# Transformer trunk layer: two FFNs around window and latent attention

A Trainium2 kernel in raw Bass, and a series of changes to it. Each change is traced through the code, then its result is given.

The kernel runs a feed-forward block, a mixing block of sliding-window and latent attention with gates, a second feed-forward block and a final norm. Weights stream into four `staged` slots, the scalar engine makes `w_hi` and the vector engine the remainder `w_lo` in two slots each, and the tensor engine multiplies into PSUM banks. Attention takes 48 steps, 16 for windows and 32 for latent heads: scores, masked maximum, exponentials, normalisation, transposes and value products, with `probs`, `probs_t` and the score and transpose banks alternating by step. Value products collect in `bank[O_BANK]`, bank 2, which the scalar engine empties with `read_output`, while filler pieces of other products run between the steps. All order across engines comes from explicit semaphores such as `t_read`, `pv_done`, `o_read`, `grp_ready` and `grp_read`.

## The inputs

The reference program's inputs, by name, type and shape:

~~~text
x: float32 [1, 512, 1024]
ffn1_norm: float32 [1, 1024]
ffn1_w1: float32 [1, 1024, 2816]
ffn1_w3: float32 [1, 1024, 2816]
ffn1_w2: float32 [1, 2816, 1024]
mix_norm: float32 [1, 1024]
w_in: float32 [1, 1024, 1952]
mla_q_norm: float32 [1, 384]
mla_w_uq: float32 [1, 384, 768]
mla_kv_norm: float32 [1, 256]
mla_w_ukv: float32 [1, 256, 1024]
rel_table: float32 [32, 16]
swa_sinks: float32 [1, 16]
w_gate: float32 [1, 1024, 2048]
w_o_mla: float32 [1, 512, 1024]
w_o_swa: float32 [1, 1024, 1024]
w_out: float32 [1, 1024, 1024]
ffn2_norm: float32 [1, 1024]
ffn2_w1: float32 [1, 1024, 2816]
ffn2_w3: float32 [1, 1024, 2816]
ffn2_w2: float32 [1, 2816, 1024]
final_norm: float32 [1024]
~~~

## The kernel

This version passes the check below. Parts that the changes do not touch are left out, as marked.

~~~python
import concourse.bass as bass
from concourse import mybir
from contextlib import ExitStack
import numpy as np
D, S, FF = 1024, 512, 2816
P = 128
KD = D // P
EPS = 1e-6
CHUNK = 64
NC = S // CHUNK
TT = S // P
NEG = -1e30
QR, KVR, ROPE, NOPE, VD = 384, 256, 32, 64, 64
MH = 8
SH, SKV, SD = 16, 2, 64
SG = SH // SKV
BUCKETS, MAX_DIST = 32, 128
BAND = 2 * CHUNK
NDIST = BAND + CHUNK - 1
PARTS = (8, 8, 6)
UNIT = 8 * P
STAGED, SPLIT = 4, 2
U_KS, U_VS, U_QS, U_LAT, U_KPE, U_UK, U_UV, U_UQ, U_GATE, U_OA, U_OB, U_OUT, U_MIX = (
    0, 1, 2, 10, 15, 16, 17, 18, 21, 37, 41, 49, 57)
G_QS, G_LAT, G_SUM, G_SPREAD, G_KPE, G_UK, G_UV, G_UQ, G_GATE, G_OA, G_OB, G_OUT, G_MIX = (
    2, (10, 11, 12, 14, 16), {"kv": 13, "q": 18}, {"kv": 15, "q": 23}, 17, 19, 24, 28, 36, 52, 60, 68, 76)
FFN_UNITS = 2 * sum(PARTS) + KD * len(PARTS)
MIX_U = MIX_G = FFN_UNITS
FFN2_U, FFN2_G = MIX_U + U_MIX, MIX_G + G_MIX
UNITS = FFN2_U + FFN_UNITS
W_STEPS, M_STEPS = NC * 2, MH * TT
STEPS = W_STEPS + M_STEPS
# ... lines 33 to 77 left out
def trunk_layer(nc, x_t, gains, ffn1_w1, ffn1_w3, ffn1_w2, ffn2_w1, ffn2_w3, ffn2_w2, w_in, w_kpe, w_uk,
# ... lines 79 to 81 left out
    ALU, ACT, AX = mybir.AluOpType, mybir.ActivationFunctionType, mybir.AxisListType
    bias_rows = nc.dram_tensor("bias_rows", [SH, CHUNK, NDIST], f32)
    with ExitStack() as ctx:
        def sb(name, shape, dt=f32, scope=ctx):
            return scope.enter_context(nc.sbuf_tensor(name, shape, dt))
        def sem(name):
            return ctx.enter_context(nc.semaphore(name))
# ... lines 89 to 137 left out
        bank = [ctx.enter_context(nc.psum_tensor(f"bank{b}", [P, S], f32)) for b in range(8)]
        O_BANK, S_BANK, T_BANK, RMS_BANK, SUM_BANK = 2, 4, 6, 6, 7
        def filler_bank(r):
            return bank[(3, 0, 1)[(r - G_LAT[0]) % 3]]
        staged_in = [sem(f"staged_in{n}") for n in range(STAGED)]
# ... lines 143 to 168 left out
        NORM_TILES = (KD, KD, KVR // P, QR // P, KD, KD)
# ... lines 170 to 175 left out
        LATENT = {"kv": (NORM_KV, (0, 1)), "q": (NORM_Q, (2, 3, 4))}
        PLAN = fillers()
        POOL_OUT = (6, 7)
        M_SCALE = float(NOPE + ROPE) ** -0.5
        FFNS = ((0, 0, 0, ffn1_w1, ffn1_w3, ffn1_w2), (FFN2_U, FFN2_G, sum(PARTS), ffn2_w1, ffn2_w3, ffn2_w2))
        def loop(eng, n, body, first=0, last=0):
            for i in range(first):
                body(i)
            if n - last - first == 1:
                body(first)
            elif n - last > first:
                with eng.Fori(first, n - last) as i:
                    body(i)
            for i in range(n - last, n):
                body(i)
# ... lines 191 to 197 left out
        def m_step(n):
            m = n - W_STEPS
            return m // (2 * TT) * 2 + m % 2, m // 2 % TT
        PAIR_END = {W_STEPS + 2 * TT * (pair + 1) - 1: pair for pair in range(MH // 2)}
        block = ctx.enter_context(nc.Block())
        @block.sync
        def _(sp):
            def load(src, u, i=0):
                wait_past(sp, lo_done, u - STAGED + 1 + 4 * i)
                cols = int(np.prod(src.shape[1:]))
                sp.dma_start(staged[:, u % STAGED, 0:cols], src).then_inc(staged_in[u % STAGED], 16)
            def ffn_loads(ub, w1, w3, w2):
                f0 = 0
                for nf in PARTS:
                    def up(i):
                        for j in range(2):
                            load(w1[f0 + 2 * i + j], ub + 2 * j, i)
                            if isinstance(i, int) and ub + i == 0 and j == 0:
                                sp.dma_start(x[:, 0, :], x_t[:, 0, :]).then_inc(x_in[0], 16)
                                sp.dma_start(x[:, 1, :], x_t[:, 1, :]).then_inc(x_in[1], 16)
                            load(w3[f0 + 2 * i + j], ub + 2 * j + 1, i)
                            if isinstance(i, int) and ub + i == 0 and j == 0:
                                for k in range(2, KD):
                                    sp.dma_start(x[:, k, :], x_t[:, k, :]).then_inc(x_in[k], 16)
                                for to, of in ((one, ones), (idn, ident), (rope_sb, rope), (mask_sb, mask),
                                               (sink, sinks)):
                                    sp.dma_start(to.ap(), of).then_inc(const_in, 16)
                    loop(sp, nf // 2, up, first=1 if ub == 0 else 0)
                    ub += 2 * nf
                    def down(i):
                        for j in range(4):
                            load(w2[4 * i + j, :, f0 * P:(f0 + nf) * P], ub + j, i)
                    loop(sp, KD // 4, down)
                    ub += KD
                    f0 += nf
            ffn_loads(0, ffn1_w1, ffn1_w3, ffn1_w2)
            sp.wait_ge(rows_out, 16)
            for half in range(2):
                for pair in range(SG // 2):
                    src = bass.AP(bias_rows, (2 * pair + half) * CHUNK * NDIST + CHUNK - 1,
                                  [[NDIST - 1, CHUNK], [SG * CHUNK * NDIST, SKV], [1, BAND]])
                    sp.dma_start(bias[half * CHUNK:(half + 1) * CHUNK, pair], src).then_inc(bias_in, 16)
            u = MIX_U
            for t in range(2):
                load(w_in[5 + t], u + U_KS + t)
            def tiles_of(w, first_unit):
                def body(i):
                    for j in range(4):
                        load(w[4 * i + j], MIX_U + first_unit + j, i)
                return body
            loop(sp, 2, tiles_of(w_in[7:7 + SG], U_QS))
            for t in range(5):
                load(w_in[t], u + U_LAT + t)
            load(w_kpe, u + U_KPE)
            load(w_uk, u + U_UK)
            load(w_uv, u + U_UV)
            for t in range(3):
                load(w_uq[t], u + U_UQ + t)
            loop(sp, 4, tiles_of(w_gate, U_GATE))
            loop(sp, 1, tiles_of(w_oa, U_OA))
            loop(sp, 2, tiles_of(w_ob, U_OB))
            loop(sp, 2, tiles_of(w_out, U_OUT))
            ffn_loads(FFN2_U, ffn2_w1, ffn2_w3, ffn2_w2)
            sends = ((dve_made, 1, 0, 1), (dve_made, 2, 1, 2), (pool_made, 1, 6, 7), (dve_made, 4, 2, 4),
                     (pool_made, 2, 7, 8), (dve_made, 6, 4, 6))
            for made, value, first, end in sends:
                sp.wait_ge(made, value)
                sp.dma_start(out[:, first:end, :], x[:, first:end, :]).then_inc(out_sent, 16)
            sp.wait_ge(out_sent, 16 * len(sends))
        @block.gpsimd
        def _(pool):
            def clear_acc(n):
                if n >= 2:
                    pool.wait_ge(*summed_at[n - 2])
                pool.memset(acc[:, n % 2, :], 0.0).then_inc(acc_clear, 1)
            def add_square(n, t, i=0):
                s = sq_base[n] + t
# ... lines 275 to 279 left out
            def root(n):
                if n in (NORM_KV, NORM_Q):
                    pool.wait_ge(grp_read, summed_at[n][1])
                else:
                    pool.wait_ge(var_ready, spread_at[n])
                pool.wait_ge(half_ready, 1)
                pool.tensor_tensor(rstd[:, :], var[:, :], minus_half[:, :], ALU.pow).then_inc(root_ready, 1)
            def ffn_program(fb, n, of, bring=None):
                root(of)
# ... lines 289 to 305 left out
            def send_bias_rows():
                pool.wait_ge(rel_copied, 1)
                src = rel_rows[:, :].unsqueeze(1).to_broadcast([SH, CHUNK, NDIST])
                pool.dma_start(bias_rows.ap(), src).then_inc(rows_out, 16)
            pool.memset(minus_half[:, :], -0.5).then_inc(half_ready, 1)
            clear_acc(NORM_X1)
            for t in range(KD):
# ... lines 313 to 323 left out
            def normalise(n):
                alone(swa_probs, n + 1)
                pool.wait_ge(swa_rden, n + 1)
                tiles = probs[:, n % 2, :].rearrange("p (t k) -> p t k", t=4)
                pool.tensor_tensor(tiles, tiles, rden[:, n % 2, :].unsqueeze(2).to_broadcast([P, 4, P]), ALU.mult)\
                    .then_inc(swa_probs, 1)
            def filler(kind, t, part):
                rope_rows = slice(NOPE, NOPE + ROPE)
                if kind == "latent" and part == 1:
                    n, first = (NORM_KV, 0) if t < 2 else (NORM_Q, 2)
                    alone(acc_done, sq_base[n] + t - first + 1)
                    add_square(n, t - first)
                elif kind == "sum":
                    alone(root_ready, LATENT[part][0] + 1)
                    root(LATENT[part][0])
                elif kind == "kpe" and part == 1:
                    alone(kpe_ready, 1)
                    pool.wait_ge(kpe_step, 2)
                    pool.tensor_tensor(km[rope_rows, 0, :], km[rope_rows, 0, :], rot[rope_rows, :], ALU.add)\
                        .then_inc(kpe_ready, 1)
                elif kind == "uq":
                    alone(q_ready, t + 1)
                    pool.wait_ge(grp_read, MIX_G + G_UQ + t + 1)
                    pool.tensor_tensor(qm[rope_rows, t, :], qm[rope_rows, t, :], rot[rope_rows, :], ALU.add)\
                        .then_inc(q_ready, 1)
# ... lines 349 to 369 left out
            for k in POOL_OUT:
                pool.tensor_tensor(x[:, k, :], x[:, k, :], rms[:, :], ALU.mult).then_inc(pool_made, 1)
        @block.scalar
        def _(act):
            act.wait_ge(half_ready, 1)
            nc.scalar.activation(corr[:, :], minus_half[:, :], ACT.Copy).then_inc(table_in, 1)
            act.dma_start(gain[:, :, 0], gains).then_inc(gain_in, 16)
            act.dma_start(hot[:, :], onehot).then_inc(rel_in, 16)
            act.dma_start(rel[:, :], rel_table).then_inc(rel_in, 16)
            def split_hi(u, i=0):
                if isinstance(i, int) and u + 4 * i >= UNITS:
                    return
                act.wait_ge(staged_in[u % STAGED], 16 * (u // STAGED + 1) + 16 * i)
                if u >= SPLIT:
                    act.wait_ge(grp_ready, groups_by(u - SPLIT) + 4 * i)
                else:
                    wait_past(act, grp_ready, u - SPLIT + 1 + 4 * i)
                nc.scalar.activation(w_hi[:, u % SPLIT, :], staged[:, u % STAGED, :], ACT.Copy).then_inc(hi_done, 1)
            def square(n, src, t, i=0):
                s = sq_base[n] + t
# ... lines 390 to 396 left out
            def up_tile(u, g, f, j, i):
# ... lines 398 to 401 left out
                act.wait_ge(grp_read, g + 2 + 4 * i)
                nc.scalar.activation(h_hi[:, 2 * i + j, :], hid[:, j, :], ACT.Copy).then_inc(h_hi_done, 1)
            def down_tiles(u, g, n, layer, i, final=False):
                for j in range(4):
                    split_hi(u + j + SPLIT, i)
                    if n is None:
                        continue
                    square_free(n, j, i)
                    act.wait_ge(grp_read, g + j + 1 + 4 * i)
                    if layer is not None:
                        scale_hi(layer, j, i)
                    square(n, x[:, 4 * i + j, :], j, i)
                    if n == NORM_OUT:
                        k = 4 * i + j
                        nc.scalar.activation(x[:, k, :], x[:, k, :], ACT.Copy, scale=gain[:, 3 * KD + k, :])\
                            .then_inc(out_scaled, 1)
            def ffn_program(u, g, fb, n, layer):
                for p, nf in enumerate(PARTS):
                    def up(i):
                        up_tile(u, g, fb, 0, i)
                        up_tile(u + 2, g + 2, fb + 1, 1, i)
                    if p == 0:
                        for j in range(3):
                            split_hi(u + j + SPLIT)
                        for j in range(2):
                            act.wait_ge(grp_read, g + 2 * j + 1)
                            nc.scalar.activation(silu[:, j, :], a_rms[:, j, :], ACT.Tanh, scale=0.5).then_inc(tanh_done, 1)
                            if j == 1:
                                split_hi(u + 3 + SPLIT)
                            act.wait_ge(grp_read, g + 2 * j + 2)
                            nc.scalar.activation(h_hi[:, j, :], hid[:, j, :], ACT.Copy).then_inc(h_hi_done, 1)
                        with act.Fori(1, nf // 2) as i:
                            up(i)
                    else:
                        loop(act, nf // 2, up)
                    u, g, fb = u + 2 * nf, g + 2 * nf, fb + nf
                    end = p == len(PARTS) - 1
                    loop(act, 2, lambda i: down_tiles(u, g, n if end else None, layer, i),
                         last=1 if u + KD == UNITS else 0)
                    u, g = u + KD, g + KD
            split_hi(0)
            act.wait_ge(gain_in, 16)
            for k in range(KD):
                act.wait_ge(x_in[k], 16)
                scale_hi(0, k)
                if k == 2:
                    split_hi(1)
                if k >= 2:
                    square_free(NORM_X1, k - 2)
                    square(NORM_X1, x[:, k - 2, :], k - 2)
            for k in (KD - 2, KD - 1):
                square_free(NORM_X1, k)
                square(NORM_X1, x[:, k, :], k)
            ffn_program(0, 0, 0, NORM_MIX, 1)
            u, g = MIX_U, MIX_G
            def exponentials(n):
                b = bank[S_BANK + n % 2]
                act.wait_ge(max_ready, n + 1)
                if n >= 2:
                    act.wait_ge(t_ready, n - 1)
                if n < W_STEPS:
                    nc.scalar.activation(sinkd[:, n % 2, :], sinkd[:, n % 2, :], ACT.Exp)
                    for t in range(4):
                        e = nc.scalar.activation(probs[:, n % 2, t * P:(t + 1) * P], b[:, t * P:(t + 1) * P], ACT.Exp,
                                                 bias=nmax[:, n % 2, t:t + 1], accum_out=den[:, n % 2, t:t + 1])
                    e.then_inc(exp_done, 1)
                else:
                    keys = query_keys(m_step(n)[1])
                    nc.scalar.activation(probs[:, n % 2, 0:keys], b[:, 0:keys], ACT.Exp, bias=nmax[:, n % 2, 0:1],
                                         scale=M_SCALE, accum_out=den[:, n % 2, 0:1]).then_inc(exp_done, 1)
            def read_transposed(n):
                cols = S if n < W_STEPS else query_keys(m_step(n)[1])
                act.wait_ge(t_ready, n + 1)
                if n >= 2:
                    act.wait_ge(pv_done, n - 1)
                nc.scalar.activation(probs_t[:, n % 2, 0:cols], bank[T_BANK + n % 2][:, 0:cols], ACT.Copy)\
                    .then_inc(t_read, 1)
            def read_output(n):
                if n < W_STEPS:
                    c, half = n // 2, n % 2
                    act.wait_ge(pv_done, n + 1)
                    nc.scalar.activation(qs[:, 2 * half:2 * half + 2, c, :, :],
                                         bank[O_BANK][:, half * 2 * P:(half + 1) * 2 * P]
                                         .rearrange("p (a b c) -> p a b c", a=2, b=2),
                                         ACT.Copy).then_inc(o_read, 1)
                elif n in PAIR_END:
                    pair = PAIR_END[n]
                    act.wait_ge(pv_done, n + 1)
                    nc.scalar.activation(qm[:, 2 * pair, :], bank[O_BANK][:, :], ACT.Copy)\
                        .then_inc(o_read, 1)
            def om_hi(pairs):
                for pair in pairs:
                    act.wait_ge(s_ready, STEPS)
                    act.wait_ge(o_read, W_STEPS + pair + 1)
                    nc.scalar.activation(om[:, 0, pair, :], qm[:, 2 * pair, :], ACT.Copy).then_inc(om_hi_done, 1)
            def filler(kind, t, part):
                if kind == "latent" and part == 1:
                    split_hi(u + U_LAT + t + SPLIT)
                    n, first = (NORM_KV, 0) if t < 2 else (NORM_Q, 2)
                    act.wait_ge(grp_read, g + G_LAT[t] + 1)
                    square_free(n, t - first)
                    square(n, lat[:, t, :], t - first)
                elif kind == "round":
                    act.wait_ge(grp_read, g + G_SPREAD[part] + 1)
                    for k in LATENT[part][1]:
                        nc.scalar.activation(lat_hi[:, k, :], lat[:, k, :], ACT.Copy).then_inc(lat_hi_done, 1)
                elif kind == "kpe" and part == 1:
                    split_hi(u + U_KPE + SPLIT)
                elif kind == "uk":
                    act.wait_ge(grp_read, g + G_UK + t)
                    act.wait_ge(grp_ready, g + G_UK + t + 1)
                    b = filler_bank(G_UK + t)
                    nc.scalar.activation(km[0:NOPE, 2 * t, :], b[0:NOPE, :], ACT.Copy)
                    nc.scalar.activation(km[0:NOPE, 2 * t + 1, :], b[NOPE:2 * NOPE, :], ACT.Copy).then_inc(grp_read, 1)
                    if t == 3:
                        split_hi(u + U_UK + SPLIT)
                elif kind == "uv":
                    act.wait_ge(grp_read, g + G_UV + t)
                    act.wait_ge(grp_ready, g + G_UV + t + 1)
                    nc.scalar.activation(vm[:, t, :], filler_bank(G_UV + t)[:, :], ACT.Copy).then_inc(grp_read, 1)
                    if t == 3:
                        split_hi(u + U_UV + SPLIT)
                elif kind == "uq":
                    act.wait_ge(grp_ready, g + G_UQ + t + 1)
                    nc.scalar.activation(qm[0:NOPE, t, :], filler_bank(G_UQ + t)[0:NOPE, :], ACT.Copy)\
                        .then_inc(q_nope, 1)
                    for w in range(U_UQ, U_GATE):
                        if groups_by(u + w) == g + G_UQ + t + 1:
                            split_hi(u + w + SPLIT)
                elif kind == "gate" and part == 1:
                    split_hi(u + U_GATE + t + SPLIT)
                    act.wait_ge(grp_read, g + G_GATE + t + 1)
                    nc.scalar.activation(gates[:, t // 2, t % 2, :], gates[:, t // 2, t % 2, :], ACT.Tanh,
                                         scale=0.5).then_inc(gate_tanh, 1)
            for w in range(U_LAT):
                if w == U_LAT - 1:
                    exponentials(0)
                split_hi(u + w + SPLIT)
                if w == 4:
                    act.wait_ge(vband_banked, 1)
                    for half in range(2):
                        nc.scalar.activation(vband[:, 4 * half:4 * half + 4, :].rearrange("p a b -> p (a b)"),
                                             bank[S_BANK + half][:, :], ACT.Copy).then_inc(vband_ready, 1)
            exponentials(1)
            for piece in PLAN[0]:
                filler(*piece)
            for n in range(STEPS):
                if n >= 1:
                    read_output(n - 1)
                read_transposed(n)
                if n + 2 < STEPS:
                    exponentials(n + 2)
                for piece in PLAN[n + 1]:
                    filler(*piece)
            om_hi(range(3))
            read_output(STEPS - 1)
            om_hi((3,))
            filler("gate", 2 * KD - 1, 1)
            def swa_hi(k):
                act.wait_ge(grp_ready, g + G_OA)
                nc.scalar.activation(xg_hi[:, k, :].rearrange("p (c q) -> p c q", c=NC), qs[:, k // 2, :, k % 2, :],
                                     ACT.Copy).then_inc(swa_hi_done, 1)
            for d in range(KD):
                swa_hi(d)
                if d % 2 == 1:
                    split_hi(u + U_OA + d // 2 + SPLIT)
            def ob_tiles(i):
                for j in range(4):
                    split_hi(u + U_OB + j + SPLIT, i)
                    act.wait_ge(sum_made, j + 1 + 4 * i)
                    nc.scalar.activation(summed[:, 4 * i + j, 0, :], gsum[:, j % 2, :], ACT.Copy)\
                        .then_inc(sum_hi_done, 1)
            loop(act, 2, ob_tiles)
            loop(act, 2, lambda i: down_tiles(u + U_OUT, g + G_OUT, NORM_X2, 2, i))
            ffn_program(FFN2_U, FFN2_G, sum(PARTS), NORM_OUT, None)
            act.wait_ge(rms_banked, spread_at[NORM_OUT])
            nc.scalar.activation(rms[:, :], bank[RMS_BANK][:, :], ACT.Copy).then_inc(rms_ready, 1)
        @block.vector
        def _(dve):
            def split_lo(u, i=0):
                if isinstance(i, int) and u + 4 * i >= UNITS:
                    return
                dve.wait_ge(hi_done, u + 1 + 4 * i)
                nc.vector.tensor_tensor(w_lo[:, u % SPLIT, :], staged[:, u % STAGED, :],
                                        w_hi[:, u % SPLIT, :].bitcast(f32), ALU.subtract).then_inc(lo_done, 1)
# ... lines 587 to 597 left out
            def rstd_columns(n):
# ... lines 599 to 605 left out
                if n == 0:
                    dve.wait_ge(table_in, 1)
                done(nc.vector.tensor_tensor(corr[:, :], rstd[:, :], rstd[:, :], ALU.mult))
                done(nc.vector.scalar_tensor_tensor(out=corr[:, :], in0=corr[:, :], scalar=-0.5, in1=var[:, :],
# ... lines 610 to 639 left out
            def down_tiles(u, g, factor, layer, i):
                for j in range(4):
                    k = 4 * i + j
                    dve.wait_ge(grp_ready, g + j + 1 + 4 * i)
                    nc.vector.scalar_tensor_tensor(out=x[:, k, :], in0=bank[(g + j) % 4][:, :], scalar=factor,
                                                   in1=x[:, k, :], op0=ALU.mult, op1=ALU.add).then_inc(grp_read, 1)
                    split_lo(u + j + SPLIT, i)
                    if layer is not None:
                        scale_lo(layer, j, i)
            def ffn_program(u, g, fb, layer, n, bring=None):
                for p, nf in enumerate(PARTS):
                    def up(i):
                        up_tile(u, g, fb, 0, i)
                        up_tile(u + 2, g + 2, fb + 1, 1, i)
# ... lines 654 to 688 left out
            steps = [0]
            def scores(n):
                b = bank[S_BANK + n % 2]
                def done(ins):
                    ins.then_inc(s_step, 1)
                    steps[0] += 1
                    dve.wait_ge(s_step, steps[0])
                dve.wait_ge(s_ready, n + 1)
                if n >= 2:
                    dve.wait_ge(exp_done, n - 1)
                if n < W_STEPS:
                    c, half = n // 2, n % 2
                    tiles = b[:, :].rearrange("p (t k) -> p t k", t=4)
                    done(nc.vector.tensor_tensor(b[:, :], b[:, :],
                                                 bias[:, 2 * half:2 * half + 2].rearrange("p a b c -> p (a b c)"),
                                                 ALU.add))
                    if c == 0:
                        done(nc.vector.memset(tiles[:, :, 0:CHUNK], NEG))
                    done(nc.vector.reduce_max(smax[:, n % 2, :], tiles, AX.X))
                    done(nc.vector.tensor_tensor(smax[:, n % 2, :], smax[:, n % 2, :], sink[:, half, :], ALU.max))
                    nc.vector.tensor_tensor(sinkd[:, n % 2, :], sink[:, half, :], smax[:, n % 2, :], ALU.subtract)
                    nc.vector.tensor_scalar(nmax[:, n % 2, :], smax[:, n % 2, :], -1.0, None, ALU.mult)\
                        .then_inc(max_ready, 1)
                else:
                    keys = query_keys(m_step(n)[1])
                    done(nc.vector.tensor_tensor(b[:, keys - P:keys], b[:, keys - P:keys], mask_sb[:, :], ALU.add))
                    done(nc.vector.reduce_max(smax[:, n % 2, 0:1], b[:, 0:keys], AX.X))
                    nc.vector.tensor_scalar(nmax[:, n % 2, 0:1], smax[:, n % 2, 0:1], -M_SCALE, None, ALU.mult)\
                        .then_inc(max_ready, 1)
# ... lines 718 to 736 left out
            def om_lo(pairs):
                for pair in pairs:
                    dve.wait_ge(om_hi_done, pair + 1)
                    nc.vector.tensor_tensor(om[:, 1, pair, :], qm[:, 2 * pair, :], om[:, 0, pair, :].bitcast(f32),
                                            ALU.subtract).then_inc(om_ready, 1)
            def filler(kind, t, part):
                if kind == "latent" and part == 1:
                    gg = g + G_LAT[t]
                    dve.wait_ge(grp_ready, gg + 1)
                    nc.vector.tensor_tensor(lat[:, t, :], filler_bank(G_LAT[t])[:, :], rms[:, :], ALU.mult).then_inc(grp_read, 1)
                    split_lo(u + U_LAT + t + SPLIT)
                elif kind == "sum":
# ... lines 749 to 752 left out
                elif kind == "spread":
                    n, tiles = LATENT[part]
                    gg = g + G_SPREAD[part]
                    dve.wait_ge(grp_ready, gg + 1)
                    dve.wait_ge(sq_done, sq_base[n + 1])
                    dve.wait_ge(grp_read, gg)
                    for k in tiles:
                        e = nc.vector.scalar_tensor_tensor(out=lat[:, k, :], in0=lat[:, k, :],
                                                           scalar=gain[:, 4 * KD + k, :],
                                                           in1=filler_bank(G_SPREAD[part])[:, :],
                                                           op0=ALU.mult, op1=ALU.mult)
                    e.then_inc(grp_read, 1)
                elif kind == "rest":
                    for k in LATENT[part][1]:
                        dve.wait_ge(lat_hi_done, k + 1)
                        nc.vector.tensor_tensor(lat_lo[:, k, :], lat[:, k, :], lat_hi[:, k, :].bitcast(f32),
                                                ALU.subtract).then_inc(lat_ready, 1)
                elif kind == "kpe" and part == 1:
                    gg = g + G_KPE
                    dve.wait_ge(grp_ready, gg + 1)
                    nc.vector.tensor_tensor(rot[0:2 * ROPE, :], filler_bank(G_KPE)[0:2 * ROPE, :], rms[0:2 * ROPE, :],
                                            ALU.mult).then_inc(grp_read, 1)
                    split_lo(u + U_KPE + SPLIT)
                    dve.wait_ge(grp_read, gg + 1)
                    nc.vector.tensor_tensor(km[NOPE:NOPE + ROPE, 0, :], rot[0:ROPE, :], rope_sb[0:ROPE, :], ALU.mult)\
                        .then_inc(kpe_step, 1)
                    nc.vector.tensor_tensor(rot[NOPE:NOPE + ROPE, :], rot[ROPE:2 * ROPE, :], rope_sb[ROPE:2 * ROPE, :],
                                            ALU.mult).then_inc(kpe_step, 1)
                elif kind == "uk":
                    if t == 3:
                        split_lo(u + U_UK + SPLIT)
                    dve.wait_ge(kpe_ready, 1)
                    for h in range(max(2 * t, 1), 2 * t + 2):
                        nc.vector.tensor_copy(km[NOPE:NOPE + ROPE, h, :], km[NOPE:NOPE + ROPE, 0, :])\
                            .then_inc(kpe_ready, 1)
                elif kind == "uv" and t == 3:
                    split_lo(u + U_UV + SPLIT)
                elif kind == "uq":
                    gg = g + G_UQ + t
                    b = filler_bank(G_UQ + t)
                    lo, hi = slice(NOPE, NOPE + ROPE), slice(NOPE + ROPE, P)
                    dve.wait_ge(grp_ready, gg + 1)
                    if t == 0:
                        dve.wait_ge(grp_read, gg)
                    nc.vector.tensor_tensor(qm[lo, t, :], b[lo, :], rope_sb[lo, :], ALU.mult)
                    if t >= 1:
                        dve.wait_ge(q_ready, t)
                    else:
                        dve.wait_ge(kpe_ready, 1)
                    dve.wait_ge(q_nope, t + 1)
                    nc.vector.tensor_tensor(rot[lo, :], b[hi, :], rope_sb[hi, :], ALU.mult).then_inc(grp_read, 1)
                    for w in range(U_UQ, U_GATE):
                        if groups_by(u + w) == gg + 1:
                            split_lo(u + w + SPLIT)
                elif kind == "gate" and part == 1:
                    gg = g + G_GATE + t
                    dve.wait_ge(grp_ready, gg + 1)
                    nc.vector.tensor_tensor(gates[:, t // 2, t % 2, :], filler_bank(G_GATE + t)[:, :], rms[:, :],
                                            ALU.mult)\
                        .then_inc(grp_read, 1)
                    split_lo(u + U_GATE + t + SPLIT)
            for w in range(U_LAT):
                if w == 0:
                    split_lo(u + SPLIT)
                    variance(NORM_MIX, bank[SUM_BANK], var_ready)
                    rstd_columns(NORM_MIX)
# ... lines 819 to 831 left out
                if w == U_LAT - 1:
                    dve.wait_ge(bias_in, 16 * SG)
                    scores(0)
                if w >= U_QS:
                    dve.wait_ge(grp_ready, g + w + 1)
                    t = w - U_QS
                    nc.vector.scalar_tensor_tensor(out=qs[:, t // 2, :, t % 2, :],
                                                   in0=bank[(g + w) % 4][:, :].rearrange("p (c q) -> p c q", c=NC),
                                                   scalar=float(SD) ** -0.5,
                                                   in1=rms[:, :].rearrange("p (c q) -> p c q", c=NC),
                                                   op0=ALU.mult, op1=ALU.mult).then_inc(grp_read, 1)
                    split_lo(u + w + SPLIT)
            normalise(0)
            scores(1)
            for piece in PLAN[0]:
                filler(*piece)
            for n in range(STEPS):
                if n + 1 < STEPS:
                    normalise(n + 1)
                if n + 2 < STEPS:
                    scores(n + 2)
                for piece in PLAN[n + 1]:
                    filler(*piece)
            om_lo(range(4))
            filler("gate", 2 * KD - 1, 1)
            for d in range(KD):
                dve.wait_ge(swa_hi_done, d + 1)
                nc.vector.tensor_tensor(xg_lo[:, d, :].rearrange("p (c q) -> p c q", c=NC), qs[:, d // 2, :, d % 2, :],
                                        xg_hi[:, d, :].bitcast(f32).rearrange("p (c q) -> p c q", c=NC),
                                        ALU.subtract).then_inc(swa_ready, 1)
                dve.wait_ge(gate_tanh, 2 * d + 1)
                dve.wait_ge(grp_ready, g + G_OA + d + 1)
                nc.vector.scalar_tensor_tensor(out=gates[:, d, 0, :], in0=gates[:, d, 0, :], scalar=1.0,
                                               in1=bank[(g + G_OA + d) % 4][:, :], op0=ALU.add, op1=ALU.mult)\
                    .then_inc(grp_read, 1)
                if d % 2 == 1:
                    split_lo(u + U_OA + d // 2 + SPLIT)
            def ob_tiles(i):
                for j in range(4):
                    k = 4 * i + j
                    split_lo(u + U_OB + j + SPLIT, i)
                    dve.wait_ge(gate_tanh, 2 * KD)
                    dve.wait_ge(grp_ready, g + G_OB + j + 1 + 4 * i)
# ... lines 875 to 892 left out
            for k in range(KD - len(POOL_OUT)):
                nc.vector.tensor_tensor(x[:, k, :], x[:, k, :], rms[:, :], ALU.mult).then_inc(dve_made, 1)
        @block.tensor
        def _(pe):
# ... lines 897 to 945 left out
                    def up(i):
                        for j in range(4):
                            product(u + j, g + j, from_x, KD, i)
# ... lines 949 to 972 left out
            u, g = MIX_U, MIX_G
            def scores(n):
                b = bank[S_BANK + n % 2]
                if n < 2:
                    pe.wait_ge(vband_ready, 2)
                    pe.wait_ge(grp_read, g + G_QS + 4 * (n + 1))
                else:
                    pe.wait_ge(exp_done, n - 1)
                if n < W_STEPS:
                    c, half = n // 2, n % 2
                    for j in range(2):
                        pair = 2 * half + j
                        last = nc.tensor.matmul(b[:, j * 2 * BAND:(j + 1) * 2 * BAND],
                                                qs[:, pair, c, :, :].rearrange("p a b -> p (a b)"),
                                                ks[:, :, c * CHUNK:c * CHUNK + BAND], start=True, stop=True)
                    last.then_inc(s_ready, 1)
                else:
                    h, i = m_step(n)
                    if i == 0:
                        pe.wait_ge(q_ready, h + 1)
                        pe.wait_ge(kpe_ready, MH)
                    rows = slice(0, NOPE + ROPE)
                    nc.tensor.matmul(b[:, 0:query_keys(i)], qm[rows, h, norm_rows(i)], km[rows, h, 0:query_keys(i)],
                                     start=True, stop=True).then_inc(s_ready, 1)
            pair_product(u, g, from_x, KD, arrive=(xg_ready, KD))
            sum_squares(NORM_MIX)
            for w in range(U_QS, U_LAT):
# ... lines 1000 to 1009 left out
                if w == U_LAT - 2:
                    scores(0)
            def transposes(n):
                b = bank[T_BANK + n % 2]
                if n < W_STEPS:
                    pe.wait_ge(swa_probs, n + 1)
                else:
                    pe.wait_ge(mla_probs, n - W_STEPS + 1)
                if n >= 2:
                    pe.wait_ge(t_read, n - 1)
                for t in range(4 if n < W_STEPS else m_step(n)[1] + 1):
                    to = (t % 2) * 2 + t // 2 if n < W_STEPS else t
                    last = nc.tensor.transpose(b[:, to * P:(to + 1) * P], probs[:, n % 2, t * P:(t + 1) * P], idn[:, :])
                last.then_inc(t_ready, 1)
            def swa_values(n):
                half = n % 2
                pe.wait_ge(t_read, n + 1)
                if n >= 2:
                    pe.wait_ge(o_read, n - 1)
                for h in range(SKV):
                    rows = slice(h * SD, (h + 1) * SD)
                    last = nc.tensor.matmul(bank[O_BANK][rows, half * 2 * P:(half + 1) * 2 * P], vband[:, n // 2, rows],
                                            probs_t[:, n % 2, h * 2 * P:(h + 1) * 2 * P], start=True, stop=True)
                last.then_inc(pv_done, 1)
            def mla_values(n):
                h, i = m_step(n)
                pe.wait_ge(t_read, n + 2)
                if i == 0:
                    pe.wait_ge(o_read, W_STEPS + h // 2)
                    pe.wait_ge(grp_read, g + G_UV + TT)
                for t in range(i + 1):
                    for head in (h, h + 1):
                        rows = slice((head - h) * VD, (head - h + 1) * VD)
                        e = nc.tensor.matmul(bank[O_BANK][rows, norm_rows(i)],
                                             vm[:, t, head * VD:(head + 1) * VD],
                                             probs_t[:, (n + head - h) % 2, norm_rows(t)],
                                             start=t == 0, stop=t == i)
                        if t == i:
                            e.then_inc(pv_done, 1)
# ... lines 1049 to 1062 left out
            def filler(kind, t, part):
                if kind == "latent":
                    half_product(u + U_LAT + t, G_LAT[t], part)
                elif kind == "kpe":
                    half_product(u + U_KPE, G_KPE, part, 2 * ROPE)
                elif kind == "gate":
                    half_product(u + U_GATE + t, G_GATE + t, part)
                elif kind == "sum":
                    sum_squares(LATENT[part][0], next_bank(G_SUM[part]), grp_ready)
                elif kind == "spread":
                    spread_rms(LATENT[part][0], next_bank(G_SPREAD[part]), grp_ready)
                elif kind == "uk":
                    unit_ready(u + U_UK)
                    o = next_bank(G_UK + t)[:, :]
                    pe.wait_ge(lat_ready, 2)
                    for k in range(2):
                        last = three(o, slice((2 * t + k) * P, (2 * t + k + 1) * P), u + U_UK, *latent(k),
                                     k == 0, k == 1)
                    last.then_inc(grp_ready, 1)
                elif kind == "uv":
                    unit_ready(u + U_UV)
                    slot = (u + U_UV) % SPLIT
                    o = next_bank(G_UV + t)[:, :]
                    for k in range(2):
                        vh, vl = (w[:, slot, k * S:(k + 1) * S] for w in (w_hi, w_lo))
                        ch, cl = (v[:, k, norm_rows(t)] for v in (lat_hi, lat_lo))
                        nc.tensor.matmul(o, ch, vh, start=k == 0, stop=False)
                        nc.tensor.matmul(o, ch, vl, start=False, stop=False)
                        last = nc.tensor.matmul(o, cl, vh, start=False, stop=k == 1)
                    last.then_inc(grp_ready, 1)
                elif kind == "uq":
                    o = next_bank(G_UQ + t)[:, :]
                    pe.wait_ge(lat_ready, 5)
                    for k in range(3):
                        tile = 3 * t + k
                        unit_ready(u + U_UQ + tile // 8)
                        last = three(o, slice((tile % 8) * P, (tile % 8 + 1) * P), u + U_UQ + tile // 8,
                                     *latent(2 + k), k == 0, k == 2)
                    last.then_inc(grp_ready, 1)
            filler(*PLAN[0][0])
            scores(1)
            for piece in PLAN[0][1:]:
                filler(*piece)
            for n in range(STEPS):
                if n + 2 < STEPS:
                    scores(n + 2)
                transposes(n)
                for piece in PLAN[n + 1]:
                    filler(*piece)
                if n < W_STEPS:
                    swa_values(n)
                elif n % 2 == 1:
                    mla_values(n - 1)
            filler("gate", 2 * KD - 1, 0)
            filler("gate", 2 * KD - 1, 1)
            pe.wait_ge(om_ready, MH // 2)
            for d in range(KD):
                uu, gg = u + U_OA + d // 2, g + G_OA + d
                unit_ready(uu)
                if d < 2:
                    pe.wait_ge(grp_read, gg - 1)
                o = bank_free(gg)[:, :]
                for k in range(4):
                    tile = d % 2 * 4 + k
                    last = three(o, slice(tile * P, (tile + 1) * P), uu, om[:, 0, k, :], om[:, 1, k, :], k == 0, k == 3)
                last.then_inc(grp_ready, 1)
            pe.wait_ge(swa_ready, KD)
# ... lines 1130 to 1204 left out
def kernel(**inputs):
# ... lines 1206 to 1209 left out
    for name, a in lay_out({k: np.asarray(v) for k, v in inputs.items()}).items():
        a = np.ascontiguousarray(a)
        arrays[f"in_{name}"] = a
        args[name] = nc.dram_tensor(f"in_{name}", a.shape, mybir.dt.from_np(a.dtype), kind="ExternalInput").ap()
    args["out"] = nc.dram_tensor("out", (P, KD, S), mybir.dt.float32, kind="ExternalOutput").ap()
# ... lines 1215 to 1219 left out
~~~

## The check

Each version is built for the chip and then run in the instruction-level simulator with its race detector on. The run must end, and the outputs must be finite and agree with the reference within bounds. A version can fail by a data race (a PSUM bank conflict among them), a semaphore race, a deadlock, NaN or inf, wrong values, a read of memory that it has not written, or a refusal by the build. The simulator fills memory that was never written with NaN and refuses most reads of bytes that still belong to an earlier tile.

## Change 1, to the kernel above

~~~diff
--- before.py
+++ after.py
@@ -546,8 +546,8 @@
             for piece in PLAN[0]:
                 filler(*piece)
             for n in range(STEPS):
-                if n >= 1:
-                    read_output(n - 1)
+                if n >= 2:
+                    read_output(n - 2)
                 read_transposed(n)
                 if n + 2 < STEPS:
                     exponentials(n + 2)
@@ -1107,13 +1107,14 @@
                 if n + 2 < STEPS:
                     scores(n + 2)
                 transposes(n)
+                if 1 <= n <= W_STEPS:
+                    swa_values(n - 1)
+                elif n > W_STEPS and n % 2 == 0:
+                    mla_values(n - 2)
                 for piece in PLAN[n + 1]:
                     filler(*piece)
-                if n < W_STEPS:
-                    swa_values(n)
-                elif n % 2 == 1:
-                    mla_values(n - 1)
             filler("gate", 2 * KD - 1, 0)
+            mla_values(STEPS - 2)
             filler("gate", 2 * KD - 1, 1)
             pe.wait_ge(om_ready, MH // 2)
             for d in range(KD):
~~~

The change delays `read_output` by one more step on the scalar engine and issues `swa_values` and `mla_values` one step later on the tensor engine, ahead of the fillers. Two things are to be checked: whether every output that must leave `bank[O_BANK]` is still read once, and whether the waits of `swa_values(n)` order its writes to that bank after `read_output(n - 1)`.

The scalar loop calls `read_output(n - 2)` for n from 2 to 47, so for steps 0 to 45, and `read_output(STEPS - 1)` adds step 47. Step 46 lies past `W_STEPS`, 16, and `PAIR_END` holds 23, 31, 39 and 47, so a call for 46 would do nothing. Sixteen window outputs and four pair outputs each leave the bank once.

`swa_values(1)` writes columns 256 to 511 of bank 2. It waits for `t_read` 2, raised by `read_transposed(1)` in scalar step 1, and `if n >= 2:` skips its `o_read` wait. `read_output(0)` reads columns 0 to 255 in scalar step 2, behind `read_transposed(1)`, and waits only for `pv_done` 1, which `swa_values(0)` raises in tensor step 1.

Once `t_read` is 2 and `pv_done` is 1, neither waits for the other. For later n the wait on n - 1 reaches no further than `read_output(n - 2)`. The Trainium skill's "PSUM — Partial Sum Buffer" page counts disjoint columns of one bank and quadrant as a collision, so this is a data race.

Verdict: it fails with a data race.

Result: the version failed with a data race.

~~~text
PsumBankConflict: PSUM bank conflict (core 0): Activation READ(bank2) and the earlier PE WRITE(bank2) both use PSUM bank 2, partitions 0-31, and nothing orders them: the earlier instruction is PE instruction #1928 and engine Activation is only synchronized with PE instructions through #1909. Two engines may not access one 2048-byte PSUM bank within the same 32-partition quadrant at the same time, reads included and whether or not their bytes overlap (here partitions 0-63 on PE and 0-127 on Activation): the bank is one single-ported RAM per partition and the hardware does not arbitrate. On trn2 the NEFF runs to completion and NRT reports TRAINIUM_NC_ERROR_TYPE_PSUM_COLLISION (NRT_EXEC_COMPLETED_WITH_ERR, code 1004), a colliding read can return corrupted data and a colliding Activation or DVE write is mostly dropped; measured for every pairing of a PE write, an Activation read or write and a DVE read or write in one block, clean across quadrants and across banks. Order the two with a semaphore wait, or put them on different banks. (neuron-cc's scheduler fences such pairs, in a pass concourse does not run; Tile serializes the accesses to each PSUM bank.)
[cut]
~~~

## Change 2, to the kernel above

~~~diff
--- before.py
+++ after.py
@@ -546,9 +546,9 @@
             for piece in PLAN[0]:
                 filler(*piece)
             for n in range(STEPS):
+                read_transposed(n)
                 if n >= 1:
                     read_output(n - 1)
-                read_transposed(n)
                 if n + 2 < STEPS:
                     exponentials(n + 2)
                 for piece in PLAN[n + 1]:
@@ -1024,8 +1024,8 @@
             def swa_values(n):
                 half = n % 2
                 pe.wait_ge(t_read, n + 1)
-                if n >= 2:
-                    pe.wait_ge(o_read, n - 1)
+                if n >= 1:
+                    pe.wait_ge(o_read, n)
                 for h in range(SKV):
                     rows = slice(h * SD, (h + 1) * SD)
                     last = nc.tensor.matmul(bank[O_BANK][rows, half * 2 * P:(half + 1) * 2 * P], vband[:, n // 2, rows],
~~~

The change puts `read_transposed(n)` before `read_output(n - 1)` on the scalar engine and makes `swa_values(n)` wait for `o_read` to reach `n`. Two things are to be checked: whether `o_read` can reach `n` without the scalar engine waiting on `swa_values(n)` itself, and whether `mla_values` starts writing `bank[O_BANK]` only after the outputs there have been read.

Scalar step n runs `read_transposed(n)`, which waits for `t_ready` n + 1 and `pv_done` n - 1, then `read_output(n - 1)`, which waits for `pv_done` n and raises `o_read` to n. `transposes(n)` supplies `t_ready` n + 1 in tensor step n, ahead of the fillers and of `swa_values(n)`. `swa_values(n - 1)` supplies `pv_done` n in tensor step n - 1. The increment of `swa_values(n)` is n + 1, which neither scalar call needs, and both calls still stand before `exponentials(n + 2)` and the scalar fillers. So `o_read` reaches n without a circle, and each window write follows the previous read.

`mla_values(16)` has i equal to 0 and waits for `o_read` 16, which includes `read_output(15)`. Each call raises `pv_done` by 2, so the four calls of pair 0 take it from 16 to 24, the count `read_output(23)` awaits. That read makes `o_read` 17, which `mla_values(24)` awaits; steps 32 and 40 await 18 and 19. Calls with i from 1 to 3 extend a pair whose read comes after all four.

Verdict: it passes the check.

Result: the version passed the check.

## Change 3, on top of change 2

~~~diff
--- before.py
+++ after.py
@@ -778,22 +778,26 @@
                         .then_inc(kpe_step, 1)
                     nc.vector.tensor_tensor(rot[NOPE:NOPE + ROPE, :], rot[ROPE:2 * ROPE, :], rope_sb[ROPE:2 * ROPE, :],
                                             ALU.mult).then_inc(kpe_step, 1)
+                    split_lo(u + U_KPE + SPLIT)
                 elif kind == "uk":
+                    gg = g + G_UK + t
+                    b = filler_bank(G_UK + t)
+                    dve.wait_ge(grp_ready, gg + 1)
+                    nc.vector.tensor_copy(km[0:NOPE, 2 * t, :], b[0:NOPE, :])
+                    nc.vector.tensor_copy(km[0:NOPE, 2 * t + 1, :], b[NOPE:2 * NOPE, :]).then_inc(grp_read, 1)
                     if t == 3:
                         split_lo(u + U_UK + SPLIT)
-                    dve.wait_ge(kpe_ready, 1)
-                    for h in range(max(2 * t, 1), 2 * t + 2):
-                        nc.vector.tensor_copy(km[NOPE:NOPE + ROPE, h, :], km[NOPE:NOPE + ROPE, 0, :])\
-                            .then_inc(kpe_ready, 1)
-                elif kind == "uv" and t == 3:
-                    split_lo(u + U_UV + SPLIT)
+                elif kind == "uv":
+                    gg = g + G_UV + t
+                    dve.wait_ge(grp_ready, gg + 1)
+                    nc.vector.tensor_copy(vm[:, t, :], filler_bank(G_UV + t)[:, :]).then_inc(grp_read, 1)
+                    if t == 3:
+                        split_lo(u + U_UV + SPLIT)
                 elif kind == "uq":
                     gg = g + G_UQ + t
                     b = filler_bank(G_UQ + t)
                     lo, hi = slice(NOPE, NOPE + ROPE), slice(NOPE + ROPE, P)
                     dve.wait_ge(grp_ready, gg + 1)
-                    if t == 0:
-                        dve.wait_ge(grp_read, gg)
                     nc.vector.tensor_tensor(qm[lo, t, :], b[lo, :], rope_sb[lo, :], ALU.mult)
                     if t >= 1:
                         dve.wait_ge(q_ready, t)
@@ -846,10 +850,10 @@
             for piece in PLAN[0]:
                 filler(*piece)
             for n in range(STEPS):
+                if n + 2 < STEPS:
+                    scores(n + 2)
                 if n + 1 < STEPS:
                     normalise(n + 1)
-                if n + 2 < STEPS:
-                    scores(n + 2)
                 for piece in PLAN[n + 1]:
                     filler(*piece)
             om_lo(range(4))
@@ -1107,13 +1111,14 @@
                 if n + 2 < STEPS:
                     scores(n + 2)
                 transposes(n)
+                if 1 <= n <= W_STEPS:
+                    swa_values(n - 1)
+                elif n > W_STEPS and n % 2 == 0:
+                    mla_values(n - 2)
                 for piece in PLAN[n + 1]:
                     filler(*piece)
-                if n < W_STEPS:
-                    swa_values(n)
-                elif n % 2 == 1:
-                    mla_values(n - 1)
             filler("gate", 2 * KD - 1, 0)
+            mla_values(STEPS - 2)
             filler("gate", 2 * KD - 1, 1)
             pe.wait_ge(om_ready, MH // 2)
             for d in range(KD):
~~~

The change gives the vector engine copies into `km` and `vm` in place of the rope-row copies, moves its `scores` before `normalise`, and delays the value products. Two things are to be checked: whether the rope rows of `km` are written for all heads and `kpe_ready` reaches `MH`, and whether `grp_read` and `lo_done` rise exactly once per group and unit.

`scores(16)` on the tensor engine waits for `kpe_ready` to reach `MH`, 8. In the version it starts from, the pool's add gives 1 and the vector engine's `uk` copies give 1, 2, 2 and 2, for heads 1 to 7. The diff deletes those seven copies, so seven heads lose the writer of their rope rows and `scores(16)` would wait for ever.

The `kpe` branch already calls `split_lo(u + U_KPE + SPLIT)`, and the diff adds the same call at its end. The unit is 68 + 15 + 2 = 85, slot 1 of `w_lo`. Both calls wait for `hi_done` 86. Between them stands a wait on `grp_read`, which the `rot` multiply ahead of the first call raises, so nothing orders the second write of the slot after the first. `lo_done` also gains one extra, and `grp_read` doubles for eight groups because the scalar engine keeps its copies.

`G_KPE` 17 precedes `G_UK` 19, and this branch feeds the `kpe_ready` that `scores(16)` awaits. The unordered double write of `w_lo` is therefore met first.

Verdict: it fails with a data race.

Result: the version failed with a data race.

~~~text
RaceCondition: Single-core race (core 0)
WRITE(w_lo) without proper synchronization with prior op WRITE(w_lo) which is DVE instruction #324, but this WRITE is only synchronized with DVE instructions through #323.
Prior Instruction I-3739 : DVE TensorTensor wait:S[hi_done]>=86 out=[dt.float32r@w_lo_set+1024:[[2048, 128], [1, 1024]]] in=[dt.float32@staged_set+1024:[[4096, 128], [1, 1024]], dt.float32@w_hi_set+1024:[[2048, 128], [1, 1024]]] op=AluOpType.subtract  update:S[lo_done]++1
Current Instruction I-3744 : DVE TensorTensor wait:S[hi_done]>=86 out=[dt.float32r@w_lo_set+1024:[[2048, 128], [1, 1024]]] in=[dt.float32@staged_set+1024:[[4096, 128], [1, 1024]], dt.float32@w_hi_set+1024:[[2048, 128], [1, 1024]]] op=AluOpType.subtract  update:S[lo_done]++1
~~~
